# A change to a kernel

A Trainium2 kernel in Tile. Each change is traced through the code before it is run; then its result is given, and at the end why.

## The inputs

From the reference program:

~~~python
D_MODEL = 1024
BATCH = 1
SEQ = 1024
DEPTH = 1
SSD_D_INNER = 1024
SSD_HEAD_DIM = 64
SSD_HEADS = SSD_D_INNER // SSD_HEAD_DIM
SSD_GROUPS = 2
SSD_D_STATE = 128
SSD_CONV = 4
SSD_CHUNK = 128
SSD_CONV_DIM = SSD_D_INNER + 2 * SSD_GROUPS * SSD_D_STATE
SSD_NORM_EPS = 1e-5
DA_HEADS = 8
DA_HEAD_DIM = 64
DA_WIDTH = DA_HEADS * 2 * DA_HEAD_DIM
ROPE_THETA = 500000.0
ROPE_DIM = DA_HEAD_DIM // 4
Q_BLOCK = 128
SUBLN_EPS = 1e-5
D_FF = 2816
FFN_CONV = 3
N_BRANCH = 2
NORM_EPS = 1e-6
IN_SPLITS = (
    SSD_D_INNER,
    SSD_D_INNER + SSD_CONV_DIM,
    SSD_D_INNER + SSD_CONV_DIM + SSD_HEADS,
    SSD_D_INNER + SSD_CONV_DIM + SSD_HEADS + DA_WIDTH,
    SSD_D_INNER + SSD_CONV_DIM + SSD_HEADS + 2 * DA_WIDTH,
    SSD_D_INNER + SSD_CONV_DIM + SSD_HEADS + 3 * DA_WIDTH,
)
IN_WIDTH = SSD_D_INNER + SSD_CONV_DIM + SSD_HEADS + 3 * DA_WIDTH + N_BRANCH * D_MODEL
kernel_name = 'hybrid_ssd_diffattn_gated_convffn'
~~~

The reference program's inputs, by name, type and shape:

~~~text
x: float32 [1, 1024, 1024]
c: float32 [1, 1024]
w_ada: float32 [1, 1024, 6144]
b_ada: float32 [1, 6144]
pre_norm1_w: float32 [1, 1024]
w_in: float32 [1, 1024, 7696]
conv_ssd_w: float32 [1, 4, 1536]
conv_ssd_b: float32 [1, 1536]
dt_bias: float32 [1, 16]
a_log: float32 [1, 16]
d_skip: float32 [1, 16]
ssd_norm_w: float32 [1, 1024]
w_ssd_o: float32 [1, 1024, 1024]
lambda_q1: float32 [1, 64]
lambda_k1: float32 [1, 64]
lambda_q2: float32 [1, 64]
lambda_k2: float32 [1, 64]
subln_w: float32 [1, 128]
w_attn_o: float32 [1, 1024, 1024]
w_out: float32 [1, 1024, 1024]
post_norm1_w: float32 [1, 1024]
pre_norm2_w: float32 [1, 1024]
w_up: float32 [1, 1024, 5632]
conv_ffn_w: float32 [1, 3, 5632]
conv_ffn_b: float32 [1, 5632]
w_down: float32 [1, 2816, 1024]
post_norm2_w: float32 [1, 1024]
~~~

## The kernel

This version passes the check below. Parts that the changes do not touch are left out, as marked.

~~~python
import math
from collections import deque
from contextlib import ExitStack
import numpy as np
import concourse.bass as bass
import concourse.tile as tile
from concourse import mybir
from concourse._compat import with_exitstack
F32 = mybir.dt.float32
F32R = mybir.dt.float32r
AF = mybir.ActivationFunctionType
ALU = mybir.AluOpType
AX = mybir.AxisListType
P = 128
D = 1024
S = 1024
HALF = 512
KD = D // P
# ... lines 19 to 25 stand in the diff
NVEC = 269
R_DTB, R_AL, R_DS, R_LAM = 0, 16, 32, 48
NROW = 48 + 256
class Slots:
    def __init__(self, pool, n):
        self.pool = pool
        self.free_list = list(range(n))
        self.of = {}
    def get(self, name, dtype=F32, shape=(P, D)):
        k = self.free_list.pop(0)
        t = self.pool.tile(list(shape), dtype, tag=f"s{k}", name=name, bufs=1)
        self.of[id(t)] = (k, t)
        return t
    def take(self, old, *args):
        self.put(old)
        return self.get_last(*args)
    def get_last(self, *args):
        self.free_list.insert(0, self.free_list.pop())
        return self.get(*args)
    def put(self, *tiles):
        for t in tiles:
            k, _ = self.of.pop(id(t))
            self.free_list.append(k)
@with_exitstack
def kernel_body(ctx: ExitStack, tc: tile.TileContext, a: dict, out: bass.AP, dbg=None):
    nc = tc.nc
    V, A, G, T, SP = nc.vector, nc.scalar, nc.gpsimd, nc.tensor, nc.sync
    cp = ctx.enter_context(tc.tile_pool(name="cp", bufs=1))
    wp = ctx.enter_context(tc.tile_pool(name="wp", bufs=1))
    sp = ctx.enter_context(tc.tile_pool(name="sp", bufs=1))
    pp = ctx.enter_context(tc.tile_pool(name="pp", bufs=1, space=bass.MemoryType.PSUM))
    dp = ctx.enter_context(tc.tile_pool(name="dp", bufs=1, space=bass.MemoryType.DRAM))
    SL = Slots(sp, NSLOT)
    def const(name, shape, dtype=F32):
        return cp.tile(shape, dtype, tag=name, name=name)
# ... lines 61 to 64 left out
    def ps_wa(name):
        return pp.tile([P, HALF], F32, tag="wa", name=name, bufs=2)
    def ps_wb(name):
        return pp.tile([P, HALF], F32, tag="wb", name=name, bufs=1)
    def ps_wc(name):
        return pp.tile([P, HALF], F32, tag="wc", name=name, bufs=1)
    def split(hi, lo, raw):
        A.activation(hi, raw, AF.Copy)
        V.tensor_tensor(lo, raw, hi.bitcast(F32), op=ALU.subtract)
    def load_block(ap, name):
        raw = wp.tile([P, KD, P], F32, tag="wraw", name=f"{name}_raw", bufs=3)
        SP.dma_start(raw.rearrange("p k c -> p (k c)"), ap)
        hi = wp.tile([P, KD, P], F32R, tag="whi", name=f"{name}_hi", bufs=4)
        lo = wp.tile([P, KD, P], F32R, tag="wlo", name=f"{name}_lo", bufs=4)
        split(hi, lo, raw)
        return hi, lo
    def load_moving(src, k0, nk, c0, w, name):
        raw = wp.tile([P, nk, w], F32, tag="wraw", name=f"{name}_raw", bufs=3)
        SP.dma_start(raw, src[k0 * P : (k0 + nk) * P, c0 : c0 + w].rearrange("(k p) c -> p k c", p=P))
        hi = wp.tile([P, nk, w], F32R, tag="whi", name=f"{name}_hi", bufs=4)
        lo = wp.tile([P, nk, w], F32R, tag="wlo", name=f"{name}_lo", bufs=4)
        split(hi, lo, raw)
        return hi, lo
    def mm3(ps, pairs):
        n = len(pairs)
        for i, ((lh, ll), (rh, rl)) in enumerate(pairs):
            T.matmul(ps, lh, rh, start=(i == 0), stop=False)
            T.matmul(ps, lh, rl, start=False, stop=False)
            T.matmul(ps, ll, rh, start=False, stop=(i == n - 1))
    def block_half(ps, w, x, half):
        mm3(ps, [((w[0][:, k, :], w[1][:, k, :]), (x[k][half][:, 0, :], x[k][half][:, 1, :])) for k in range(KD)])
    def new_hl(name):
        return SL.get(name, F32R, (P, 2, HALF))
# ... lines 98 to 109 stand in the diff
    V.memset(nhalf, -0.5)
    def rstd_of(dst, ss, mean_scale, eps):
        V.tensor_scalar(dst, ss, mean_scale, eps, op0=ALU.mult, op1=ALU.add)
# ... lines 113 to 315 stand in the diff
    yd = [dp.tile([P, D], F32, tag=f"yd{i}", name=f"yd{i}") for i in range(8)]
    gsd = [dp.tile([P, S], F32, tag=f"gsd{j}", name=f"gsd{j}") for j in range(8)]
    gad = [dp.tile([P, S], F32, tag=f"gad{j}", name=f"gad{j}") for j in range(8)]
    msd = [dp.tile([P, S], F32, tag=f"msd{j}", name=f"msd{j}") for j in range(8)]
    atd = [dp.tile([P, S], F32, tag=f"atd{j}", name=f"atd{j}") for j in range(8)]
    x1d = [dp.tile([P, D], F32, tag=f"x1d{i}", name=f"x1d{i}") for i in range(8)]
# ... lines 322 to 329 left out
    rowd = [dp.tile([1, D], F32, tag=f"rowd{i}", name=f"rowd{i}") for i in range(4)]
    xcd = dp.tile([P, 8, KD, P], F32, tag="xcd", name="xcd")
    h12d = [dp.tile([P, S], F32, tag=f"h12d{k}", name=f"h12d{k}") for k in range(KH)]
    def store_qk(kind, b, hi, lo):
        hi, lo = hi.bitcast(F32), lo.bitcast(F32)
# ... lines 335 to 342 left out
                pieces.append((m, 16 + d0, r, n))
                r += n
        for m, d0, r, n in pieces:
            if kind == "w_q":
                SP.dma_start(qd[m][d0 : d0 + n, :], hi[r : r + n, :])
                SP.dma_start(qd[m][64 + d0 : 64 + d0 + n, :], lo[r : r + n, :])
# ... lines 349 to 355 stand in the diff
    thirds = ((0, 346), (346, 346), (692, 348))
    z_raw, wz = [], []
    def fetch_z(c0, wdt, kp):
        raw = zraw[:, :, :wdt] if kp == 3 else wp.tile([P, 2, wdt], F32, tag="wraw", name=f"wz{c0}_{kp}_raw", bufs=3)
        SP.dma_start(raw, a["w_zdt"][2 * kp * P : (2 * kp + 2) * P, c0 : c0 + wdt].rearrange("(k p) c -> p k c", p=P))
        return raw
    def split_z(c0, wdt, kp, raw):
        hi = wp.tile([P, 2, wdt], F32R, tag="whi", name=f"wz{c0}_{kp}_hi", bufs=4)
        lo = wp.tile([P, 2, wdt], F32R, tag="wlo", name=f"wz{c0}_{kp}_lo", bufs=4)
        split(hi, lo, raw)
# ... lines 366 to 368 left out
    def x_load():
        if not x_loads:
            return
        n, m = x_loads.pop(0)
        kind, i, j = pairs[m]
        src = {"gs": ("w_gate", "w_gate"), "xbc": ("w_xbc", "w_xbc"), "qk": ("w_q", "w_k")}[kind]["fv".index(n)]
        t = xw[n, m] = wp.tile([P, 2, KH, P], F32, tag="wraw", name=f"xw{n}{m}", bufs=3)
        SP.dma_start(t.rearrange("p h k c -> p (h k c)"), a[src][(i, j)["fv".index(n)]])
    def x_left(m, p):
# ... lines 378 to 380 left out
        if n == "t4":
            return xw["v", m][:, 1]
        i, j = {"t2": (0, 0), "t1": (0, 1), "t3": (1, 0), "b22": (1, 1)}[n]
        return sab[i][:, j]
    def x_split(m, p):
        i = 7 * m + p
        t = xhl[m, p] = wp.tile([P, 2, KH, P], F32R, tag=("whi", "wlo")[i % 2], name=f"xw{m}_{order[p][0]}", bufs=4)
        A.activation(t[:, 0], x_left(m, p), AF.Copy)
        V.tensor_tensor(t[:, 1], x_left(m, p), t[:, 0].bitcast(F32), op=ALU.subtract)
    def x_sum(m, i):
        if m >= len(pairs):
            return
        (a11, a12), (a21, a22) = [[xw[n, m][:, h] for h in range(2)] for n in "fv"]
        (s2, s1), (s3, s4) = [[t[:, h] for h in range(2)] for t in sab]
        o, x_, y_, op = ((s1, a21, a22, ALU.add), (s2, s1, a11, ALU.subtract), (s3, a11, a21, ALU.subtract), (s4, a12, s2, ALU.subtract))[i]
        V.tensor_tensor(o, x_, y_, op=op)
    def x_ahead(m, p):
        m, p = m + p // 7, p % 7
        if m < len(pairs):
            x_split(m, p)
            if p in (4, 6):
                x_load()
    def x_mms(m, p):
# ... lines 404 to 406 left out
        for k in range(KH):
            wh, wl = t[:, 0, k, :], t[:, 1, k, :]
            xh_, xl_ = HX[n][k][:, 0, :], HX[n][k][:, 1, :]
# ... lines 410 to 414 left out
    def ada_load():
        nonlocal n_ald
        if n_ald < 32:
            r, k = divmod(n_ald, KD)
            ada_of[n_ald] = adas[n_ald % len(adas)]
            SP.dma_start(ada_of[n_ald], a["w_ada"][k * P : (k + 1) * P, r * D : (r + 1) * D])
            n_ald += 1
    def ada_sum(load=True):
        nonlocal n_ada
        r, k = divmod(n_ada, KD)
        acc, src = accr[r % 2], ada_of.pop(n_ada)
        n_ada += 1
        if k == 0:
            V.tensor_scalar(acc, src, scl[:, 0:1], None, op0=ALU.mult)
        else:
            V.scalar_tensor_tensor(acc, src, scl[:, k : k + 1], acc, op0=ALU.mult, op1=ALU.add)
# ... lines 431 to 434 left out
    def post(m, step):
# ... lines 436 to 438 left out
        if kind == "gs":
            if step % 4 == 0:
                A.activation(c_, c_, AF.Tanh, scale=0.5)
                SP.dma_start(gsd[b], c_)
        elif kind == "qk":
            w_ = ("w_q", "w_k")[n]
            if step % 4 == 0:
                hi = u_of[m, n] = SL.get(f"xqh{n}", F32R)
                A.activation(hi, c_, AF.Copy, scale=qscale[w_])
            elif step % 4 == 1:
                hi, lo = u_of[m, n], SL.get(f"xql{n}", F32R)
                V.scalar_tensor_tensor(lo, c_, qscale[w_], hi.bitcast(F32), op0=ALU.mult, op1=ALU.subtract)
                store_qk(w_, b, hi, lo)
                SL.put(hi, lo)
        else:
            cw = vec[:, V_CW + 4 * b : V_CW + 4 * b + 4]
            d = step % 4 + 1
            if d == 1:
                u_of[m, n] = SL.get(f"xbcT{b}")
                A.activation(u_of[m, n], c_, AF.Identity, scale=cw[:, 3:4], bias=vec[:, V_CB + b : V_CB + b + 1])
# ... lines 459 to 461 left out
            else:
                A.activation(u, u, AF.Silu)
                if b < 8:
                    SP.dma_start(xcd[:, :, b, :], u.rearrange("p (c t) -> p c t", t=P))
                    SL.put(u)
                else:
# ... lines 468 to 556 stand in the diff
        singles = ExitStack()
        pmx = singles.enter_context(tc.tile_pool(name="pmx", bufs=1, space=bass.MemoryType.PSUM))
        def ps_x(i, name):
            return pmx.tile([P, HALF], F32, tag=f"x{i}", name=name, bufs=1)
        for m, (kind, *_) in enumerate(pairs):
            last = m == len(pairs) - 1
            cg, cv = cgv[m % 2]
            x_, z_ = (0, 2) if m % 2 else (1, 3)
            bank = xbank[m] = {"X": ps_x(x_, f"xx{m}"), "Z": ps_x(z_, f"xz{m}")}
# ... lines 566 to 571 left out
            for p in range(7):
                if p == 3:
                    bank["Y"] = ps_wa(f"xy{m}")
                x_mms(m, p)
                if p == 0:
                    if m > 0:
                        x_sum(m, 3)
                    x_ahead(m, 3)
                    if m > 0:
                        A.copy(cgv[(m - 1) % 2][1][:, :HALF], xbank[m - 1]["X"])
                elif p == 1:
                    A.copy(ev_[:, 0, :], bank["X"])
                    if m > 0:
                        x_sum(m, 2)
                    x_ahead(m, 4)
                elif p == 2:
                    V.tensor_tensor(cg[:, :HALF], bank["Z"], ev_[:, 0, :], op=ALU.add)
                    x_ahead(m, 5)
                elif p == 3:
                    A.copy(ev_[:, 1, :], bank["X"])
                    x_ahead(m, 6)
                elif p == 4:
                    A.copy(ev_[:, 0, :], bank["Y"])
                    x_ahead(m, 7)
                elif p == 5:
                    V.tensor_tensor(cv[:, HALF:], bank["X"], ev_[:, 0, :], op=ALU.add)
                    x_sum(m + 1, 0)
                    x_ahead(m, 8)
                else:
                    V.tensor_tensor(cg[:, HALF:], bank["Y"], ev_[:, 1, :], op=ALU.add)
                    x_sum(m + 1, 1)
# ... lines 603 to 609 left out
                if last:
                    SL.put(*HX[order[p][0]]) if order[p][0][0] == "t" else None
                    if p == 4:
                        for k in range(KH):
                            hT[k][1] = new_hl(f"b12_{k}")
                            SP.dma_start(hT[k][1].rearrange("p h t -> p (h t)").bitcast(F32), h12d[k])
# ... lines 616 to 620 left out
                    for _ in range(max(0, p - 4)):
                        wz.append(split_z(*thirds[0], len(wz), z_raw.pop(0)))
        m = len(pairs) - 1
        A.copy(cgv[m % 2][1][:, :HALF], xbank[m]["X"])
# ... lines 625 to 631 left out
    def down_sums(k):
        (b11, b12), (b21, b22) = [(t[:, 0, :], t[:, 1, :]) for t in wdr[k % 2]]
        t1, t2, t3, t4 = wds[0][:, 0, :], wds[0][:, 1, :], wds[1][:, 0, :], wds[1][:, 1, :]
        V.tensor_tensor(t1, b12, b11, op=ALU.subtract)
        yield
        V.tensor_tensor(t2, b22, t1, op=ALU.subtract)
        SP.dma_start(wtd["12"][:, k, :, :], wds[0])
        yield
        V.tensor_tensor(t3, b22, b12, op=ALU.subtract)
        yield
        V.tensor_tensor(t4, b21, t2, op=ALU.subtract)
# ... lines 643 to 659 left out
    aexp = const("aexp", [P, NH])
    CH = 8 * NH
    f = lambda t: t.rearrange("p c h -> p (c h)")
    def decays_a():
        t0 = f(sp0_)
        t1 = sp1_
        x_ = f(dtr)
# ... lines 667 to 670 left out
        V.tensor_scalar(t1, t0, 2.0, None, op0=ALU.add)
# ... lines 672 to 674 left out
        V.tensor_tensor(t0, t0, t1, op=ALU.mult)
        yield
        V.tensor_tensor(t1, t0, t0, op=ALU.mult)
# ... lines 678 to 686 left out
        V.tensor_tensor(dtf, dtf, t0, op=ALU.mult)
        yield
        V.scalar_tensor_tensor(dtf, x_, 0.0, dtf, op0=ALU.max, op1=ALU.add)
# ... lines 690 to 707 left out
    def decays_c():
        at_ = SL.get("acs", F32R)
        V.memset(acT.bitcast(F32), 0.0)
        for half in range(2):
            pt = ps_wa(f"acT_ps{half}")
# ... lines 713 to 717 left out
    def decays_d():
        src = acd.rearrange("(n h) (c l) -> n c h l", n=2, l=P)
# ... lines 720 to 731 left out
    def ada_row(r):
        g, acc = r + 2, accr[r % 2]
        br, nr = brow[0:1, :], nrow[0:1, :]
        for half in range(2):
# ... lines 736 to 745 left out
    with tc.manual_schedule(engines={EN.PE, EN.DVE, EN.Activation, EN.SP}):
# ... lines 747 to 805 left out
    vev = SL.get("vev", F32, (P, 2, HALF))
    SL.put(hi_t)
    GW = HALF
# ... lines 809 to 825 left out
        for _ in range(min(n, len(bg))):
# ... lines 827 to 834 left out
        raw = wp.tile([P, 2, HALF], F32, tag="wraw", name=f"wv{vh}_{kp}_raw", bufs=3)
        SP.dma_start(raw, a["w_v"][2 * kp * P : (2 * kp + 2) * P, vh * HALF : (vh + 1) * HALF].rearrange("(k p) c -> p k c", p=P))
        return raw
    def split_v(vh, kp, raw):
        hi = wp.tile([P, 2, HALF], F32R, tag="whi", name=f"wv{vh}_{kp}_hi", bufs=4)
        lo = wp.tile([P, 2, HALF], F32R, tag="wlo", name=f"wv{vh}_{kp}_lo", bufs=4)
# ... lines 841 to 843 left out
        def low(k):
            return lambda: V.tensor_tensor(lo[:, k], raw[:, k], hi[:, k].bitcast(F32), op=ALU.subtract)
# ... lines 846 to 885 left out
        for _ in range(n):
# ... lines 887 to 892 left out
    def chunk_in(u):
        c, g, tok, hs, gs, y = at_(u)
# ... lines 895 to 897 left out
        px, pc = pm[:, 0, :], pm[:, 1, :]
# ... lines 899 to 911 left out
    def chunk_decay(u):
        c, g, tok, hs, gs, y = at_(u)
# ... lines 914 to 922 left out
    def chunk_mask(u, b4):
        c, g, tok, hs, gs, y = at_(u)
        mv = M[g][:, 4 * b4 : 4 * b4 + 4, :]
        V.tensor_tensor(mv, mv, cbm[:, g : g + 1, :].broadcast_to([P, 4, P]), op=ALU.mult)
    def chunk_out(u, mask):
        c, g, tok, hs, gs, y = at_(u)
# ... lines 929 to 933 left out
        py = ps_wb(f"py{c}_{g}")
# ... lines 935 to 942 left out
    def chunk_state(u):
        c, g, tok, hs, gs, y = at_(u)
# ... lines 945 to 953 left out
    def chunk_norm(c):
        y = yt[c % 2]
        def square():
            for g in range(2):
                gs = slice(g * GW, (g + 1) * GW)
# ... lines 959 to 961 left out
        def scale():
            for g in range(2):
                gs = slice(g * GW, (g + 1) * GW)
# ... lines 965 to 985 left out
            seq_w[n] = wp.tile([P, KD, P], F32, tag="wraw", name=f"{kind}{b}_raw", bufs=3)
# ... lines 987 to 991 left out
    with tc.manual_schedule(engines={EN.PE, EN.DVE, EN.Activation, EN.SP}):
# ... lines 993 to 1004 left out
        V.reduce_sum(lams, lamt, axis=AX.X)
# ... lines 1006 to 1051 left out
        for dst, src in ((khi_, khd), (klo_, kld)):
# ... lines 1053 to 1060 left out
        ps = (ps_wa, ps_wb, ps_wa, ps_wc)[n_turn % 4](f"ytr{k}_{half}")
# ... lines 1062 to 1067 left out
    hi, lo = [SL.get(f"th{n}", F32R) for n in ("hi", "lo")]
# ... lines 1069 to 1074 left out
            seq_w[n] = [wp.tile([P, KD, P], F32R, tag=f"w{x_}", name=f"{seq[n][0]}{seq[n][1]}_{x_}", bufs=4) for x_ in ("hi", "lo")]
# ... lines 1076 to 1079 left out
        G.tensor_tensor(qf, qf, ropc, op=ALU.mult)
        V.tensor_tensor(sw, sw, rops, op=ALU.mult)
        V.tensor_tensor(qf, qf, sw, op=ALU.add)
        split(hi, lo, qf)
    turns = [((0, 1), (2, 3, 4)), ((5, 6, 7), ())] * 2
    with tc.manual_schedule(engines={EN.PE, EN.DVE, EN.Activation, EN.SP}):
# ... lines 1086 to 1145 left out
    blocks = [(kind, b) for b in (3, 4, 5) for kind in ("w_q", "w_k")] + [("ga", 0)]
# ... lines 1147 to 1153 left out
            raws[n] = wp.tile([P, KD, P], F32, tag="wraw", name=f"{kind}{j}_raw", bufs=3)
            SP.dma_start(raws[n].rearrange("p k c -> p (k c)"), a["w_gate"][8 + j] if kind == "ga" else a[kind][j])
    def split_later(n):
# ... lines 1157 to 1160 left out
        hi = wp.tile([P, KD, P], F32R, tag="whi", name=f"{kind}{j}_hi", bufs=4)
        lo = wp.tile([P, KD, P], F32R, tag="wlo", name=f"{kind}{j}_lo", bufs=4)
        splits[n] = hi, lo
        def part(k0):
            return lambda: V.tensor_tensor(lo[:, k0 : k0 + 4], raw[:, k0 : k0 + 4], hi[:, k0 : k0 + 4].bitcast(F32), op=ALU.subtract)
# ... lines 1166 to 1202 left out
    def load_heads(j):
        b = j % 2
        last = 2 + ((j + 1) * 96 - 1) // P
# ... lines 1206 to 1215 left out
        for _ in range(n):
# ... lines 1217 to 1269 left out
        at = aTs[0][:, (k0 // 4 + i) % 2]
# ... lines 1271 to 1275 left out
    def values(t, k0, at, nk):
        j, i = items[t]
        grp, qi = divmod(i, 4)
        if qi == 0 and k0 == 0:
            po_of[j, grp] = ps_wc(f"o{j}_{grp}").rearrange("p (q d) -> p q d", d=P)
        for k in range(nk):
            kt = k0 + k
            T.matmul(po_of[j, grp][:, qi, :], at[:, k, :], vt[j % 2][:, kt, :], start=(kt == 0), stop=(kt == i))
# ... lines 1284 to 1308 left out
        A.activation(oe, ptr, AF.Copy, scale=subw)
# ... lines 1310 to 1332 left out
            raw_ao[j] = wp.tile([P, KD, P], F32, tag="wraw", name=f"wao{j}_raw", bufs=3)
# ... lines 1334 to 1336 left out
            hi, lo = w_ao[j] = [wp.tile([P, KD, P], F32R, tag=f"w{n}", name=f"wao{j}_{n}", bufs=4) for n in ("hi", "lo")]
# ... lines 1338 to 1342 left out
    done = 0
    with tc.manual_schedule(engines={EN.PE, EN.DVE, EN.Activation, EN.Pool}):
        for _ in range(NFIRST - 6):
# ... lines 1346 to 1480 left out
    pm = ctx.enter_context(tc.tile_pool(name="pm", bufs=1, space=bass.MemoryType.PSUM))
# ... lines 1482 to 1493 left out
        for _ in range(n):
# ... lines 1495 to 1498 left out
            t = wt[kind, m] = wp.tile([P, 2, KH, P], F32, tag="wraw", name=f"wu{kind}{m}", bufs=3)
# ... lines 1500 to 1534 left out
    def w_sum(m, i):
# ... lines 1536 to 1539 left out
        o, x_, y_, op = ((s1, a21, a22, ALU.add), (s2, s1, a11, ALU.subtract), (s3, a11, a21, ALU.subtract), (s4, a12, s2, ALU.subtract))[i]
        V.tensor_tensor(o, x_, y_, op=op)
# ... lines 1542 to 1567 left out
        V.tensor_tensor(g_, g_, uv, op=ALU.mult)
# ... lines 1569 to 1574 left out
    def up_gsum(m, i):
# ... lines 1576 to 1578 left out
        o, x_, y_, op = ((s1, l21, l22, ALU.add), (s2, s1, l11, ALU.subtract), (s3, l11, l21, ALU.subtract), (s4, l12, s2, ALU.subtract))[i]
        V.tensor_tensor(o, x_, y_, op=op)
# ... lines 1581 to 1595 left out
        half, q = divmod(i, 4)
# ... lines 1597 to 1622 left out
        V.tensor_scalar(x1, tm, r_, None, op0=ALU.mult)
    part = lambda t, k: t[k // 2][:, k % 2, :]
    col = lambda k: dict(scale=a2c[:, k : k + 1], bias=sh2c[:, k : k + 1])
    def first_half(k):
        ps = ps_wa(f"h2tr{k}_0")
# ... lines 1628 to 1631 left out
        hr = part((hb1, hb2)[k // KH], kk)
# ... lines 1633 to 1639 left out
        ps = [ps_wa(f"h2tr{k}_1") if k % 2 == 0 else ps_wb(f"h2tr{k}_1"), ps_wa(f"h2tr{k + KH}_1") if k % 2 == 0 else ps_wc(f"h2tr{k + KH}_1")]
# ... lines 1641 to 1646 left out
    def low(n, k, src):
        V.tensor_tensor(HB[n][k][:, 1, :], part(src, k), HB[n][k][:, 0, :].bitcast(F32), op=ALU.subtract)
# ... lines 1649 to 1655 left out
        V.tensor_tensor(part(tbs, k), part(c22, k), part(r1s, k), op=ALU.subtract)
        high("t2", k, tbs)
    ev_of = lambda m, i: evs[m % 2][:, i, :]
    with tc.manual_schedule(engines={EN.PE, EN.DVE, EN.Activation, EN.Pool}):
        k0, k1 = range(KH), range(KH, KD)
        units = list(range(KD))
# ... lines 1662 to 1841 left out
        def left_part(p, kp):
# ... lines 1843 to 1852 left out
            src = gld[n] if n[0] == "a" else gld["s12" if n in ("s1", "s2") else "s34"][:, :, 1 - int(n[1]) % 2, :]
# ... lines 1854 to 1861 left out
            raw = wp.tile([P, 2, HALF], F32, tag="wraw", name=f"wd{n}_{kp}_raw", bufs=3)
# ... lines 1863 to 1899 left out
        for n, x_ in enumerate(early):
            convs[2 + (n + 3) // 7, (n + 3) % 7] = x_
        for m in range(2, NPAIR):
# ... lines 1903 to 1906 left out
            for p in range(2 if m == 2 else 0, 7):
# ... lines 1908 to 1940 left out
                for f_, *x_ in todo:
                    f_(*x_)
                if m == NPAIR - 1:
# ... lines 1944 to 1949 left out
                    elif p == 5:
                        wd[0] = right_part(0, 0)
        SL.put(*hls)
        dbank = {"X": [ps_wa("dx0"), ps_wa("dx1"), ps_wb("dx2"), ps_wc("dx3")], "Y": [ps_m(i, f"dy{i}") for i in range(4)]}
        m = NPAIR - 1
        A.copy(cgv[m % 2][1][:, :HALF], banks[m]["X"])
        rest = [[(up_conv, m, i)] for i in range(4)] + [[(up_conv, m, 4), (up_gsum, m, 0)], [(up_gsum, m, i) for i in range(1, 4)]]
        for kp in range(KP):
            for q in range(4):
# ... lines 1959 to 1961 left out
                elif q == 1 and kp + 2 < KP:
                    left_part(0, kp + 2)
                elif q == 2:
                    if kp < KP - 1:
                        left_part(1, kp)
                    for f_, *x_ in rest[kp]:
                        f_(*x_)
# ... lines 1969 to 1974 left out
    ssf = const("ssf", [P, 8, 2])
    rsf = const("rsf", [P, 8])
    SP.dma_start(g2r, rowd[3].broadcast_to([P, D]))
    def finish(i, ch, src, junk):
        csl = slice(ch * HALF, (ch + 1) * HALF)
        o = fo[i][:, csl]
        A.activation(junk, src, AF.Square, accum_out=ssf[:, i, ch : ch + 1])
        V.tensor_tensor(o, src, g2r[:, csl], op=ALU.mult)
    def write_out(i):
        r_ = rsf[:, i : i + 1]
        V.tensor_tensor(r_, ssf[:, i, 0:1], ssf[:, i, 1:2], op=ALU.add)
        rstd_of(r_, r_, 1.0 / D, 1e-6)
# ... lines 1987 to 1989 left out
    for p, (ln, rn, bk) in enumerate(downs):
        bank = dbank[bk]
        last = p == len(downs) - 1
        if p > 0:
            wd = {}
            n_k = KP - 3 if last else KP
# ... lines 1996 to 2001 left out
        for q in range(4):
            if rn == "b11" or rn == "t2":
                A.copy(e_of(0, q), bank[q])
            elif rn == "b21":
# ... lines 2006 to 2008 left out
            elif rn == "t1":
                A.copy(e_of(1, q), bank[q])
            elif rn == "t3":
                V.tensor_tensor(fo[4 + q][:, HALF:], bank[q], e_of(1, q), op=ALU.add)
                finish(4 + q, 1, fo[4 + q][:, HALF:], e_of(1, q))
            elif rn == "b22":
# ... lines 2015 to 2021 left out
def host_arrays(i):
    f = lambda n: np.ascontiguousarray(i[n])[0]
    blocks = lambda w: np.ascontiguousarray(
        w.reshape(8, 128, -1, 128).transpose(2, 1, 0, 3).reshape(w.shape[1] // 128, 128, 1024)
    )
    cols = lambda v: v.reshape(-1, 128).T
    w_in = f("w_in")
    z, xbc, dtc, q, k, v, gates = np.split(w_in, [1024, 2560, 2576, 3600, 4624, 5648], axis=1)
    heads = np.arange(1024).reshape(16, 64)
    rot_first = np.concatenate([heads[:, :16].ravel(), heads[:, 16:].ravel()])
    b_ada = f("b_ada")
    taps = lambda w: w.reshape(w.shape[0], -1, 128).transpose(2, 1, 0).reshape(128, -1)
    vec = np.concatenate(
        [cols(b_ada[:1024]), cols(b_ada[1024:2048]), cols(f("pre_norm1_w")), taps(f("conv_ssd_w")), cols(f("conv_ssd_b")),
         cols(f("ssd_norm_w")), cols(f("subln_w")), taps(f("conv_ffn_w")), cols(f("conv_ffn_b"))], axis=1)
    rows = np.concatenate([f("dt_bias"), f("a_log"), f("d_skip"), f("lambda_q1"), f("lambda_k1"), f("lambda_q2"), f("lambda_k2")])[None]
    norms = np.stack([f("post_norm1_w"), f("pre_norm2_w"), f("pre_norm2_w"), f("post_norm2_w")])
    s = np.arange(128)
    inv = np.power(np.float64(500000.0), -np.arange(0, 16, 2) / 16.0).astype(np.float32)
    ang = (np.arange(1024, dtype=np.float32)[:, None] * inv[None, :]).astype(np.float64)
    cs, sn = np.cos(ang).astype(np.float32).T, np.sin(ang).astype(np.float32).T
    ropc = np.tile(np.concatenate([cs, cs]), (8, 1))
    rops = np.tile(np.concatenate([-sn, sn]), (8, 1))
    return {
# ... lines 2046 to 2054 stand in the diff
        "norms": norms,
        "w_xbc": blocks(xbc),
        "w_zdt": np.ascontiguousarray(np.concatenate([dtc, z], axis=1)),
        "w_q": blocks(q[:, rot_first]),
        "w_k": blocks(k[:, rot_first]),
        "w_v": np.ascontiguousarray(v),
        "w_gate": blocks(gates),
        "w_ssd_o": blocks(f("w_ssd_o")),
        "w_attn_o": blocks(f("w_attn_o")),
        "w_out": f("w_out"),
        "w_up": blocks(f("w_up")),
        "w_down": f("w_down"),
        "ident": np.eye(128, dtype=np.float32),
        "tri": (s[:, None] <= s[None, :]).astype(np.float32),
        "maskneg": np.where(s[None, :] <= s[:, None], np.float32(0), np.float32(NEG)).astype(np.float32),
        "sel": ((s[:, None] // 32 == np.arange(16)[None, :] % 2) & (s[:, None] % 8 == np.arange(16)[None, :] // 2) & (s[:, None] % 32 < 16)).astype(np.float32),
# ... lines 2071 to 2073 left out
def kernel(**inputs):
# ... lines 2075 to 2083 left out
    return r.results[0]["out_0_dram"].reshape(1, 1024, 1024)
~~~

## The check

Each version is built for the chip and then run in the instruction-level simulator with its race detector on. The run must end, and the outputs must be finite and agree with the reference within bounds. A version can fail by a data race, a semaphore race, a deadlock, NaN or inf, wrong values, a read of memory that it has not written, or a refusal by the build. The simulator fills memory that was never written with NaN and refuses most reads of bytes that still belong to an earlier tile. Tile gives a tile its slot at its first write; tiles of one tag take their slots in the order in which the code first writes them, while other ready work may be reordered; a deadlock over slots is found when the kernel is built.

## Change 1, to the kernel above

~~~diff
--- before.py
+++ after.py
@@ -19,7 +19,7 @@
 NH = 16
 NFF = 22
 NSLOT = 43
-WARM = 44
+WARM1, WARM2, WARM3 = 8, 24, 8
 LAM_INIT = 0.8 - 0.6 * math.exp(-0.3 * 0)
 NEG = -1.0e30
 V_B1S, V_B1C, V_PN1, V_CW, V_CB, V_SN, V_SUB, V_FW, V_FB = 0, 8, 16, 24, 72, 84, 92, 93, 225
@@ -98,12 +98,16 @@
     def dump(name, ap):
         if dbg is not None and name in dbg:
             SP.dma_start(dbg[name], ap)
+    xts = [SL.get(f"xt{i}") for i in range(8)]
+    def load_x(i):
+        SP.dma_start(xts[i], a["x"][i * P : (i + 1) * P, :])
+    load_x(0)
     cT = const("cT", [P, KD])
     SP.dma_start(cT, a["cT"])
     ident = const("ident", [P, P])
     SP.dma_start(ident, a["ident"])
+    load_x(1)
     vec = const("vec", [P, NVEC])
-    SP.dma_start(vec, a["vec"])
     ones = const("ones", [P, P])
     V.memset(ones, 1.0)
     nhalf = const("nhalf", [P, 8])
@@ -113,203 +117,110 @@
         G.tensor_tensor(dst, dst, nhalf[:, : dst.shape[-1]], op=ALU.pow)
     scl = const("scl", [P, KD])
     A.activation(scl, cT, AF.Silu)
-    scl2 = const("scl2", [P, KD, 2])
-    V.tensor_copy(scl2, scl[:, :, None].broadcast_to([P, KD, 2]))
     hT = [[new_hl(f"hT{k}_{h}") for h in range(2)] for k in range(KD)]
     ss1 = const("ss1", [P, 8])
     rs1 = const("rs1", [P, 8])
-    xts = [SL.get(f"xt{i}") for i in range(8)]
-    junk = SL.get("junk0")
-    adat = [SL.get(f"adat{i}", F32, (P, 4, 2, P)) for i in range(6)]
-    acc0 = [SL.get(f"acc0_{i}", F32, (P, 2, 2, P)) for i in range(2)]
     diag = SL.get("diag", F32, (P, 8, P))
+    crow = SL.get("crow")
+    adat = [[SL.get(f"ada{s}{n}") for n in "ac"] for s in range(3)]
+    rrow = SL.get("rrow", F32, (P, 2, HALF))
+    raw3 = SL.get("wf3_raw", F32, (P, KD, P))
     KH = KD // 2
     hr = [[[SL.get(f"hr{r}{h}{i}", F32, (P, 2, HALF)) for i in range(2)] for h in range(2)] for r in range(2)]
+    junk_a = hr[1][1][0].rearrange("p k t -> p (k t)")
+    junk_v = hr[1][1][1].rearrange("p k t -> p (k t)")
     sh1 = const("sh1", [P, KD])
     a1 = const("a1", [P, KD])
-    def load_x(i):
-        SP.dma_start(xts[i], a["x"][i * P : (i + 1) * P, :])
-    def square_x(i):
-        A.activation(junk, xts[i], AF.Square, accum_out=ss1[:, i : i + 1])
-    def rstd_x(i):
-        rstd_of(rs1[:, i : i + 2], ss1[:, i : i + 2], 1.0 / D, 1e-6)
+    b1c1 = const("b1c1", [P, KD])
+    def load_mod(j, n):
+        SP.dma_start(adat[j % 3][n], a["w_ada1"][j, n])
+    xT = {}
+    def load_xT(k):
+        xT[k] = SL.take(xts[k - 1], f"xT{k}")
+        SP.dma_start(xT[k], a["xT"][k])
+    def square_act(i):
+        A.activation(junk_a, xts[i], AF.Square, accum_out=ss1[:, i : i + 1])
+    def dot(out, in0, in1, junk):
+        V.tensor_tensor_reduce(out=junk, in0=in0, in1=in1, scale=1.0, scalar=0.0, op0=ALU.mult, op1=ALU.add, accum_out=out)
+    def square_dve(i):
+        dot(ss1[:, i : i + 1], xts[i], xts[i], junk_v)
+    def rstd_x(half):
+        rstd_of(rs1[:, 4 * half : 4 * half + 4], ss1[:, 4 * half : 4 * half + 4], 1.0 / D, 1e-6)
     def diag_x(i):
         V.tensor_scalar(diag[:, i, :], ident, rs1[:, i : i + 1], None, op0=ALU.mult)
-    def wada(j, k):
-        return adat[(2 * j + k // 4) % 6][:, k % 4]
-    def load_mod(j):
-        for b in range(2):
-            SP.dma_start(adat[(2 * j + b) % 6].rearrange("p k g c -> p (k g c)"), a["w_ada1"][2 * j + b])
-    mps = {}
-    n_b = 0
-    def next_bank(name):
-        nonlocal n_b
-        n_b += 1
-        return (ps_wb, ps_wc)[n_b % 2](name)
-    def mod_pe(j):
-        mps[j] = next_bank(f"mod{j}")
-        for g in range(2):
-            for k in range(KD):
-                T.matmul(mps[j][:, 2 * g : 2 * g + 2], wada(j, k)[:, g, :], scl2[:, k, :], start=(k == 0), stop=(k == KD - 1))
-    def mod_sum(j, k):
-        acc = acc0[j % 2][:, k % 2]
-        if k < 2:
-            V.tensor_scalar(acc, wada(j, k), scl[:, k : k + 1], None, op0=ALU.mult)
-        else:
-            V.scalar_tensor_tensor(acc, wada(j, k), scl[:, k : k + 1], acc, op0=ALU.mult, op1=ALU.add)
-        if k == KD - 1:
-            V.tensor_tensor(acc0[j % 2][:, 0], acc0[j % 2][:, 0], acc, op=ALU.add)
-    def mod_cols(j):
-        mps[j] = next_bank(f"mod{j}")
-        for g in range(2):
-            T.matmul(mps[j][:, 2 * g : 2 * g + 2], acc0[j % 2][:, 0, g, :], ones[:, 0:2], start=True, stop=True)
+    def mod_dot(j, n):
+        t = adat[j % 3][n]
+        dot((sh1, a1)[n][:, j : j + 1], t, crow, t)
     def mod_end(j):
-        mp = mps[j]
-        V.tensor_tensor(sh1[:, j : j + 1], mp[:, 0:1], vec[:, V_B1S + j : V_B1S + j + 1], op=ALU.add)
-        V.tensor_tensor(a1[:, j : j + 1], mp[:, 2:3], vec[:, V_B1C + j : V_B1C + j + 1], op=ALU.add)
-        V.scalar_tensor_tensor(a1[:, j : j + 1], a1[:, j : j + 1], 1.0, vec[:, V_PN1 + j : V_PN1 + j + 1], op0=ALU.add, op1=ALU.mult)
-    def turn_x(k, half):
-        ps = next_bank(f"xtr{k}_{half}")
+        V.tensor_tensor(sh1[:, j : j + 1], sh1[:, j : j + 1], vec[:, V_B1S + j : V_B1S + j + 1], op=ALU.add)
+        V.scalar_tensor_tensor(a1[:, j : j + 1], a1[:, j : j + 1], b1c1[:, j : j + 1], vec[:, V_PN1 + j : V_PN1 + j + 1], op0=ALU.add, op1=ALU.mult)
+    def factors(half):
+        ps = ps_wc(f"rr{half}")
+        T.matmul(ps, ones, diag[:, 4 * half : 4 * half + 4, :], start=True, stop=True)
+        A.copy(rrow[:, half, :], ps)
+    def turn_x0(half):
+        ps = ps_wc(f"xtr{half}")
         for q in range(4):
-            i = 4 * half + q
-            T.matmul(ps[:, q * P : (q + 1) * P], xts[i][:, k * P : (k + 1) * P], diag[:, i, :], start=True, stop=True)
+            T.matmul(ps[:, q * P : (q + 1) * P], xts[4 * half + q][:, :P], diag[:, 4 * half + q, :], start=True, stop=True)
         return ps
-    def make_h(k, half, ps):
-        xh = hr[k // KH][half][k % KH // 2][:, k % 2, :]
-        hi, lo = hT[k][half][:, 0, :], hT[k][half][:, 1, :]
-        A.activation(xh, ps, AF.Identity, scale=a1[:, k : k + 1], bias=sh1[:, k : k + 1])
+    xh_of = lambda k, half: hr[k // KH][half][k % KH // 2][:, k % 2, :]
+    def scale_x(k, half, eng=None):
+        (eng or G).tensor_tensor(xh_of(k, half), xT[k][:, half * HALF : (half + 1) * HALF], rrow[:, half, :], op=ALU.mult)
+    def make_h(k, half, src=None):
+        xh, hi = xh_of(k, half), hT[k][half][:, 0, :]
+        A.activation(xh, xh if src is None else src, AF.Identity, scale=a1[:, k : k + 1], bias=sh1[:, k : k + 1])
         A.activation(hi, xh, AF.Copy)
-        return lambda: V.tensor_tensor(lo, xh, hi.bitcast(F32), op=ALU.subtract)
-    firsts = (("w_xbc", 0), ("w_xbc", 1), ("w_gate", 0))
-    raw0 = [wp.tile([P, KD, P], F32, tag="wraw", name=f"wf{b}_raw", bufs=3) for b in range(3)]
-    w0 = [[wp.tile([P, KD, P], F32R, tag=f"w{n}", name=f"wf{b}_{n}", bufs=4) for n in ("hi", "lo")] for b in range(3)]
+    def low_h(k, half):
+        V.tensor_tensor(hT[k][half][:, 1, :], xh_of(k, half), hT[k][half][:, 0, :].bitcast(F32), op=ALU.subtract)
+    NF = 4
+    firsts = (("w_xbc", 0), ("w_xbc", 1), ("w_gate", 0), ("w_gate", 1))
+    raw0 = [wp.tile([P, KD, P], F32, tag="wraw", name=f"wf{b}_raw", bufs=3) for b in range(3)] + [raw3]
+    w0 = [[wp.tile([P, KD, P], F32R, tag=f"w{n}", name=f"wf{b}_{n}", bufs=4) for n in ("hi", "lo")] for b in range(NF)]
     px0 = [ps_mm("xbc0"), ps_mm("xbc1")]
     pg0 = [ps_wa("gs0_0"), ps_wa("gs0_1")]
+    pg1 = [ps_wb("gs1_0"), None]
+    bank_of = lambda b, half: px0[b][:, half, :] if b < 2 else (pg0, pg1)[b - 2][half]
     def load_first(k0, k1):
         for b, (n, i) in enumerate(firsts):
             SP.dma_start(raw0[b][:, k0:k1, :].rearrange("p k c -> p (k c)"), a[n][i][:, k0 * P : k1 * P])
-    def first_high(b, k0, k1, on_act=True):
-        if on_act:
-            A.activation(w0[b][0][:, k0:k1], raw0[b][:, k0:k1], AF.Copy)
-        else:
-            V.tensor_copy(w0[b][0][:, k0:k1], raw0[b][:, k0:k1])
+    def first_high(b, k0, k1):
+        A.activation(w0[b][0][:, k0:k1], raw0[b][:, k0:k1], AF.Copy)
     def first_low(b, k0, k1):
         V.tensor_tensor(w0[b][1][:, k0:k1], raw0[b][:, k0:k1], w0[b][0][:, k0:k1].bitcast(F32), op=ALU.subtract)
-    def products(k, half):
-        for b in range(3):
-            o = px0[b][:, half, :] if b < 2 else pg0[half]
+    def products(k, half, blocks=range(NF)):
+        for b in blocks:
+            o = bank_of(b, half)
             wh, wl = w0[b][0][:, k, :], w0[b][1][:, k, :]
             xh_, xl_ = hT[k][half][:, 0, :], hT[k][half][:, 1, :]
             T.matmul(o, wh, xh_, start=(k == 0), stop=False)
             T.matmul(o, wl, xh_, start=False, stop=False)
             T.matmul(o, wh, xl_, start=False, stop=(k == KD - 1))
-    EN = mybir.EngineType
-    with tc.manual_schedule(engines={EN.PE, EN.DVE, EN.Activation, EN.SP}):
-        for i in range(4):
-            load_x(i)
-        load_mod(0)
-        load_first(0, 2)
-        load_mod(1)
-        load_x(4)
-        load_x(5)
-        load_mod(2)
-        load_first(2, 4)
-        load_x(6)
-        load_x(7)
-        for _ in range(WARM):
+    def warm(n):
+        for _ in range(n):
             T.matmul(pg0[1][:, :P], ones, ones, start=True, stop=True)
-        for i in (0, 2):
-            square_x(i)
-            square_x(i + 1)
-            rstd_x(i)
-        mod_pe(0)
-        load_mod(3)
-        load_first(4, 8)
-        for i in range(4):
-            diag_x(i)
-        first_high(0, 0, 2, False)
-        pt0 = turn_x(0, 0)
-        mod_end(0)
-        first_high(1, 0, 2)
-        first_low(0, 0, 2)
-        low = make_h(0, 0, pt0)
-        first_high(2, 0, 2)
-        first_low(1, 0, 2)
-        first_low(2, 0, 2)
-        low()
-        pt0 = turn_x(1, 0)
-        square_x(4)
-        mod_pe(1)
-        load_mod(4)
-        square_x(5)
-        mod_end(1)
-        products(0, 0)
-        low = make_h(1, 0, pt0)
-        rstd_x(4)
-        pt0 = turn_x(2, 0)
-        for k in range(KD):
-            mod_sum(2, k)
-            if k == 1:
-                low()
-        for b in range(3):
-            first_high(b, 2, 4)
-        products(1, 0)
-        mod_cols(2)
-        load_mod(5)
-        square_x(6)
-        for b in range(3):
-            first_low(b, 2, 4)
-        mod_end(2)
-        low = make_h(2, 0, pt0)
-        square_x(7)
-        rstd_x(6)
-        low()
-        sums = [(j, k) for j in range(3, KD) for k in range(KD)]
-        for i in range(4, 8):
-            diag_x(i)
-        units = [(k, 1) for k in range(3)] + [(k, h) for k in range(3, KD) for h in range(2)]
-        last, done_before = (2, 0), None
-        for n, u in enumerate(units):
-            pt0 = turn_x(*u)
-            low = make_h(*u, pt0)
-            done, ready = None, done_before
-            for m in range(4):
-                if m == 2 and ready is not None:
-                    mod_end(ready)
-                if not sums:
-                    continue
-                j, k = sums.pop(0)
-                mod_sum(j, k)
-                if k == KD - 1:
-                    done = j
-                    if j + 3 < KD:
-                        load_mod(j + 3)
-            low()
-            if n == 0:
-                for b in range(3):
-                    first_high(b, 4, 8)
-            elif n < 4:
-                first_low(n - 1, 4, 8)
-            products(*last)
-            last = u
-            if done is not None:
-                mod_cols(done)
-            done_before = done
-        products(*last)
-        SL.put(junk, diag, *adat, *acc0, *xts)
+    gw = {}
+    def gate_load(j):
+        gw[j] = wp.tile([P, KD, P], F32, tag="wraw", name=f"wgs{j}_raw", bufs=3)
+        SP.dma_start(gw[j].rearrange("p k c -> p (k c)"), a["w_gate"][j])
+    def gate_split(j, own=False):
+        if own:
+            hi, lo = [SL.get(f"wgs{j}_{n}", F32R, (P, KD, P)) for n in ("hi", "lo")]
+        else:
+            hi, lo = [wp.tile([P, KD, P], F32R, tag=f"w{n}", name=f"wgs{j}_{n}", bufs=4) for n in ("hi", "lo")]
+        split(hi, lo, gw[j])
+        gw[j] = hi, lo
+    (r11, r12), (r21, r22) = hr
+    def sub(o, x_, y_, k, eng=None):
+        (eng or V).tensor_tensor(part(o, k), part(x_, k), part(y_, k), op=ALU.subtract)
     order = (("b11", "X"), ("b21", "Z"), ("t2", "X"), ("t1", "Y"), ("t3", "X"), ("b22", "Y"), ("t4", "X"))
     pairs = [("gs", 4, 5), ("gs", 6, 7), ("qk", 2, 2)] + [("xbc", b, b + 1) for b in range(2, 12, 2)]
     HX = {"b11": [hT[k][0] for k in range(KH)], "b21": [hT[k + KH][0] for k in range(KH)], "b22": [hT[k + KH][1] for k in range(KH)]}
     b12 = [hT[k][1] for k in range(KH)]
     qscale = {"w_q": 0.125, "w_k": 1.0}
     rows = const("rows", [P, NROW])
-    SP.dma_start(rows, a["rows"].broadcast_to([P, NROW]))
     tri = const("tri", [P, P])
-    SP.dma_start(tri, a["tri"])
     maskneg = const("maskneg", [P, P])
-    SP.dma_start(maskneg, a["maskneg"])
     selr = const("selr", [P, NH])
-    SP.dma_start(selr, a["sel"])
     sel = const("sel_r", [P, NH], F32R)
     zd = [dp.tile([P, D], F32, tag=f"zd{i}", name=f"zd{i}") for i in range(8)]
     vd = [dp.tile([P, D], F32, tag=f"vd{i}", name=f"vd{i}") for i in range(8)]
@@ -349,7 +260,7 @@
             else:
                 SP.dma_start(khd[m][d0 : d0 + n, :], hi[r : r + n, :])
                 SP.dma_start(kld[m][d0 : d0 + n, :], lo[r : r + n, :])
-    def gate_out(ps, half, dst):
+    def gate_out(ps, half, dst, vev):
         e = vev[:, half, :]
         A.activation(e, ps, AF.Tanh, scale=0.5)
         SP.dma_start(dst[:, half * HALF : (half + 1) * HALF], e)
@@ -468,89 +379,196 @@
                     xbcT[b] = u
     steps_at = {"gs": {0: (0,), 1: (4,)}, "qk": {0: (0, 1), 2: (4, 5)}, "xbc": {0: (0,), 1: (1,), 2: (2,), 3: (4,), 4: (3, 5), 5: (6,), 6: (7,)}}
     part = lambda t, k: t[k // 2][:, k % 2, :]
+    def gate_half(j, half):
+        ps = ps_wa(f"gs{j}_{half}")
+        block_half(ps, gw[j], hT, half)
+        return ps
+    def hi_of(n, k, src):
+        A.activation(HX[n][k][:, 0, :], part(src, k), AF.Copy)
+    def lo_of(n, k, src):
+        V.tensor_tensor(HX[n][k][:, 1, :], part(src, k), HX[n][k][:, 0, :].bitcast(F32), op=ALU.subtract)
+    EN = mybir.EngineType
     with tc.manual_schedule(engines={EN.PE, EN.DVE, EN.Activation, EN.SP}):
+        load_x(2)
+        load_x(3)
+        load_mod(0, 0)
+        load_mod(0, 1)
+        SP.dma_start(vec, a["vec"])
+        load_first(0, 2)
+        for i in range(4, 8):
+            load_x(i)
+        load_mod(1, 0)
+        load_mod(1, 1)
+        warm(WARM1)
+        dg = diag
+        V.tensor_tensor(dg, ident[:, None, :].broadcast_to([P, KD, P]), scl[:, :, None].broadcast_to([P, KD, P]), op=ALU.mult)
+        pc = [ps_wc("crow0"), ps_wb("crow1")]
+        for n in range(2):
+            T.matmul(pc[n], ones, dg[:, 4 * n : 4 * n + 4, :], start=True, stop=True)
+        square_act(0)
+        A.copy(crow[:, :HALF], pc[0])
+        V.tensor_copy(crow[:, HALF:], pc[1])
+        pg1[0] = ps_wb("gs1_0")
+        warm(WARM2)
+        square_dve(1)
+        square_act(2)
+        square_dve(3)
+        rstd_x(0)
+        mod_dot(0, 0)
+        for i in range(4):
+            diag_x(i)
+        pt = turn_x0(0)
+        warm(WARM3)
+        mod_dot(0, 1)
+        V.tensor_scalar(b1c1, vec[:, V_B1C : V_B1C + KD], 1.0, None, op0=ALU.add)
+        mod_end(0)
+        load_xT(1)
+        load_mod(2, 0)
+        load_mod(2, 1)
+        load_xT(2)
+        load_first(2, 4)
+        load_mod(3, 0)
+        load_mod(3, 1)
+        load_xT(3)
+        first_high(0, 0, 2)
+        make_h(0, 0, pt)
+        factors(0)
+        for b in range(1, NF):
+            first_high(b, 0, 2)
+        for b in range(2):
+            first_low(b, 0, 2)
+        low_h(0, 0)
+        for b in range(2, NF):
+            first_low(b, 0, 2)
+        products(0, 0)
+        square_act(4)
+        square_dve(5)
+        square_act(6)
+        square_dve(7)
+        rstd_x(1)
+        mod_dot(1, 0)
+        for i in range(4, 8):
+            diag_x(i)
+        pt = turn_x0(1)
+        factors(1)
+        make_h(0, 1, pt)
+        mod_dot(1, 1)
+        mod_end(1)
+        low_h(0, 1)
+        pg1[1] = ps_wc("gs1_1")
+        products(0, 1)
+        load_first(4, 8)
+        load_mod(4, 0)
+        load_mod(4, 1)
+        load_xT(4)
+        units = [(k, h) for k in range(1, KD) for h in range(2)]
+        scale_x(1, 0, V)
+        scale_x(1, 1)
+        scale_x(2, 0)
+        for n, (k, half) in enumerate(units):
+            if n + 3 < len(units):
+                scale_x(*units[n + 3])
+            make_h(k, half)
+            low_h(k, half)
+            if n == 1:
+                for b in range(NF):
+                    first_high(b, 2, 4)
+                    first_low(b, 2, 4)
+            if n in (2, 3, 4, 5):
+                first_high(n - 2, 4, 8)
+                first_low(n - 2, 4, 8)
+            if k + 1 < KD:
+                mod_dot(k + 1, half)
+                if half:
+                    mod_end(k + 1)
+            if n == 9:
+                SL.put(xts[7], xT.pop(1))
+                gate_split(2, True)
+            if n == 12:
+                SL.put(*[xT.pop(j) for j in (2, 3, 4, 5)])
+                HX["t2"] = [new_hl(f"xt2_{j}") for j in range(KH)]
+                for j in (0, 1):
+                    sub(r22, r22, r12, j)
+                    hi_of("t2", j, r22)
+            if n == 13:
+                SL.put(xT.pop(6), crow)
+                vev = SL.get("vev", F32, (P, 2, HALF))
+                gate_out(pg0[0], 0, gsd[0], vev)
+                sub(r22, r22, r12, 2)
+                hi_of("t2", 2, r22)
+                lo_of("t2", 0, r22)
+                lo_of("t2", 1, r22)
+            products(k, half)
+            if half and k + 4 < KD:
+                j = k + 4
+                load_mod(j, 0)
+                load_mod(j, 1)
+                load_xT(j)
+            if n in (6, 7):
+                gate_load(n - 4)
+            if n == 8:
+                for j in range(KH):
+                    SP.dma_start(h12d[j], b12[j].rearrange("p h t -> p (h t)").bitcast(F32))
+            if 9 <= n < 13:
+                sub(r12, r12, r11, n - 9, G)
+            if n == 11:
+                x_load()
+        SP.dma_start(rows, a["rows"].broadcast_to([P, NROW]))
+        SP.dma_start(tri, a["tri"])
+        SP.dma_start(maskneg, a["maskneg"])
+        SP.dma_start(selr, a["sel"])
         V.tensor_copy(sel, selr)
-        vev = SL.get("vev", F32, (P, 2, HALF))
+        x_load()
+        SL.put(diag, *[t for p_ in adat for t in p_], rrow, raw3, *xT.values())
+        vev1 = SL.get("vev1", F32, (P, 2, HALF))
         cgv = [None, [SL.get(f"xc{n}1") for n in "gv"]]
-        for n in ("t2", "t1", "t3", "t4"):
-            HX[n] = [new_hl(f"x{n}_{k}") for k in range(KH)]
-        gw = {}
-        def gate_load(j):
-            gw[j] = wp.tile([P, KD, P], F32, tag="wraw", name=f"wgs{j}_raw", bufs=3)
-            SP.dma_start(gw[j].rearrange("p k c -> p (k c)"), a["w_gate"][j])
-        def gate_split(j):
-            hi, lo = [wp.tile([P, KD, P], F32R, tag=f"w{n}", name=f"wgs{j}_{n}", bufs=4) for n in ("hi", "lo")]
-            split(hi, lo, gw[j])
-            gw[j] = hi, lo
-        def gate_half(j, half):
-            ps = ps_wa(f"gs{j}_{half}")
-            block_half(ps, gw[j], hT, half)
-            return ps
-        def hi_of(n, k, src):
-            A.activation(HX[n][k][:, 0, :], part(src, k), AF.Copy)
-        def lo_of(n, k, src):
-            V.tensor_tensor(HX[n][k][:, 1, :], part(src, k), HX[n][k][:, 0, :].bitcast(F32), op=ALU.subtract)
-        def sub(o, x_, y_, k):
-            V.tensor_tensor(part(o, k), part(x_, k), part(y_, k), op=ALU.subtract)
-        (r11, r12), (r21, r22) = hr
-        for j in range(1, 4):
-            gate_load(j)
-        for k in range(KH):
-            SP.dma_start(h12d[k], b12[k].rearrange("p h t -> p (h t)").bitcast(F32))
-        gate_split(1)
-        for half in range(2):
-            gate_out(pg0[half], half, gsd[0])
+        sub(r22, r22, r12, 3)
+        pg = gate_half(2, 0)
+        gate_out(pg0[1], 1, gsd[0], vev)
         for n in range(2):
             for half in range(2):
                 A.copy(cgv[1][n][:, half * HALF : (half + 1) * HALF], px0[n][:, half, :])
-        x_load()
-        pg = gate_half(1, 0)
         for k in range(KH):
-            sub(r12, r12, r11, k)
-            sub(r22, r22, r12, k)
-            hi_of("t2", k, r22)
-            if k > 0:
-                lo_of("t2", k - 1, r22)
-        gate_out(pg, 0, gsd[1])
-        gate_split(2)
+            sub(r11, r22, r11, k, G)
+        hi_of("t2", 3, r22)
+        lo_of("t2", 2, r22)
         lo_of("t2", 3, r22)
-        pg = gate_half(1, 1)
+        for half in range(2):
+            gate_out(pg1[half], half, gsd[1], vev1)
+        for n in ("t1", "t3"):
+            HX[n] = [new_hl(f"x{n}_{k}") for k in range(KH)]
+        pg_ = gate_half(2, 1)
+        gate_out(pg, 0, gsd[2], vev)
+        gate_split(3)
         x_load()
         for k in range(KH):
+            sub(r21, r21, r22, k, G)
             hi_of("t1", k, r12)
-            sub(r11, r22, r11, k)
             lo_of("t1", k, r12)
-        gate_out(pg, 1, gsd[1])
         SL.put(*r12)
         sab = [SL.get(f"xsab{i}", F32, (P, 2, KH, P)) for i in range(2)]
-        for half in range(2):
-            pg = gate_half(2, half)
-            if half == 0:
-                for k in range(KH):
-                    sub(r21, r21, r22, k)
-                    hi_of("t3", k, r11)
-                gate_split(3)
-            else:
-                for k in range(KH):
-                    lo_of("t3", k, r11)
-                    hi_of("t4", k, r21)
-            gate_out(pg, half, gsd[2])
-        x_load()
+        SL.put(*gw[2], vev1)
+        HX["t4"] = [new_hl(f"xt4_{k}") for k in range(KH)]
+        pg = gate_half(3, 0)
+        gate_out(pg_, 1, gsd[2], vev)
+        for k in range(KH):
+            hi_of("t3", k, r11)
+            lo_of("t3", k, r11)
+        x_split(0, 0)
+        x_split(0, 1)
+        pg_ = gate_half(3, 1)
+        gate_out(pg, 0, gsd[3], vev)
+        for i in range(4):
+            x_sum(0, i)
+        for k in range(KH):
+            hi_of("t4", k, r21)
+        x_split(0, 2)
+        for k in range(KH):
+            lo_of("t4", k, r21)
+        gate_out(pg_, 1, gsd[3], vev)
         SL.put(*r22, *r11)
         evs_x = [SL.get(f"xevs{i}", F32, (P, 2, HALF)) for i in range(2)]
         cgv[0] = [SL.get(f"xc{n}0") for n in "gv"]
-        for half in range(2):
-            pg = gate_half(3, half)
-            if half == 0:
-                for k in range(KH):
-                    lo_of("t4", k, r21)
-                x_split(0, 0)
-                x_split(0, 1)
-            else:
-                for i in range(4):
-                    x_sum(0, i)
-                x_split(0, 2)
-            gate_out(pg, half, gsd[3])
         SL.put(vev, *r21, *b12)
         accr = [SL.get(f"accr{i}") for i in range(2)]
         pairs_of_banks.close()
@@ -2046,9 +2064,8 @@
         "x": np.ascontiguousarray(i["x"])[0],
         "cT": np.ascontiguousarray(np.ascontiguousarray(i["c"])[0].reshape(8, 128).T),
         "w_ada": np.ascontiguousarray(f("w_ada")[:, 2048:]),
-        "w_ada1": np.ascontiguousarray(
-            f("w_ada")[:, :2048].reshape(2, 4, 128, 2, 8, 128).transpose(4, 0, 2, 1, 3, 5)
-        ).reshape(16, 128, 1024),
+        "w_ada1": np.ascontiguousarray(f("w_ada")[:, :2048].reshape(1024, 2, 8, 128).transpose(2, 1, 3, 0)),
+        "xT": np.ascontiguousarray(np.ascontiguousarray(i["x"])[0].T).reshape(8, 128, 1024),
         "b_ada": b_ada[None],
         "vec": np.ascontiguousarray(vec),
         "rows": rows,
~~~

### Trace

1. Diff in order.
 - `WARM` becomes `WARM1, WARM2, WARM3`.
 - `xts` is taken earlier; x loads 0 and 1 go out early; the `vec` load moves.
 - The prologue is rewritten: `scl2`, `junk`, `acc0` go. New slots are `crow`, `rrow` and `raw3`; `adat` keeps six; `load_xT` reuses the slots of `xts`. New helpers include `dot`, `factors`, `turn_x0` and `scale_x`. `firsts` grows to four, with a fourth `whi`/`wlo` pair and the banks `pg1`.
 - The loads of `rows`, `tri`, `maskneg`, `selr` move into the schedule.
 - `gate_out` gains a `vev` argument.
 - Two manual schedules become one, with banks wa, wb, wc and the pair banks `px0`; the gate and difference work is interleaved.
 - The host's `w_ada1` changes layout and `xT` is added.

2. Slot count. `xts` 8, `hT` 16, `diag` 1, `crow` 1, `adat` 6, `rrow` 1, `raw3` 1, `hr` 8: 42 of `NSLOT = 43`. Does `free_list.pop(0)` ever meet an empty list? `load_xT` puts `xts[k-1]` and takes that same slot back, so one stays free. At n=9, `SL.put(xts[7], xT.pop(1))` gives 3, and `gate_split(2, True)` takes 2, leaving 1. At n=12 four are put and four taken. At n=13 two are put and `vev` taken, leaving 2. After the loop `diag`, six `adat`, `rrow`, `raw3` and xT[7] add 10, giving 12. `vev1` and two `xc` leave 9; t1 and t3 leave 1; `*r12` gives 3; `sab` leaves 1; `*gw[2], vev1` gives 4; t4 leaves 0. Then `*r22, *r11` give 4, taken by `evs_x` and `cgv[0]`. The list is never overdrawn.

3. Reuse of `xts` by `xT`. `load_xT(1)` to `(3)` stand after `pt = turn_x0(0)`, which reads `xts[0..3]`; the squares of those tiles stand earlier still. `load_xT(5)` to `(7)` come inside the unit loop, after `turn_x0(1)`. Each reader is written before the tile that displaces it, so the release can be formed.

4. Weight tags. `wraw` has 3 buffers: `wf0..2`, then gate 2 at n=6, gate 3 at n=7, then an `x_load` at n=11. The last reads of `raw0[0..2]` are `first_high`/`first_low` at n=2, 3, 4, before those loads. The next `x_load` follows the split of gate 2 at n=9, and the third follows `gate_split(3)`. For `whi`/`wlo`, four `w0` pairs fill all four slots; `gate_split(3)` stands after the last `products(7, 1)`. No tile there waits for a later instruction on its own queue.

5. Host layout. `w_ada1` is reshaped to (1024, 2, 8, 128) and transposed to (8, 2, 128, 1024). `a["w_ada1"][j, n]` is then [128 columns, 1024 contraction], and `dot` against `crow`, the 1024 values of `scl` on every partition, yields one column per partition. For `crow`, `dg[p, k, c] = ident[p, c] * scl[p, k]`, and the product with `ones` gives `scl[c, k]` at index k*128+c, the matching order. `b1c1` adds the 1 once. The algebra agrees.

6. PSUM, first trips. wb: `pg1[0]` is first made by `ps_wb("gs1_0")` but replaced before any write, so that object takes no slot. `crow1` is written and read by `V.tensor_copy(crow[:, HALF:], pc[1])`, and only then the new `gs1_0` is written by `products(0, 0)`; `bank_of` looks the list up at call time. wb closes.

7. wc, with `bufs=1`, in order of first write: `crow0`, `xtr0`, `rr0`, `xtr1`, `rr1`, `gs1_1`. `crow0` is read by `A.copy(crow[:, :HALF], pc[0])`, written before `turn_x0(0)`. For half 0 the code reads `make_h(0, 0, pt)` and then `factors(0)`. So the Activation queue has the read of `xtr0` first, then `A.copy(rrow[:, 0, :], ps)` from `rr0`. The PE write of `rr0` waits for the release of `xtr0`, which `make_h` supplies. Half 0 goes through.

8. Half 1. Is its order the same? The lines are `pt = turn_x0(1)`, `factors(1)`, `make_h(0, 1, pt)`. `turn_x0` does `ps = ps_wc(f"xtr{half}")`, and `factors` does `ps = ps_wc(f"rr{half}")`, so both claim the single wc bank. `xtr1` is written by four matmuls. `factors(1)` then issues the matmul into `rr1`, whose first write needs the slot of `xtr1`. The last reader of `xtr1` is `A.activation(xh, src, AF.Identity, ...)` inside `make_h(0, 1, pt)`, since `src` is `pt`.

9. Where does that reader stand? In program order on Activation, `A.copy(rrow[:, 1, :], ps)` of `factors(1)` comes before it. The whole stretch is under `with tc.manual_schedule(engines={EN.PE, EN.DVE, EN.Activation, EN.SP})`, so PE and Activation follow the written order. The Trainium skill states that the ScalarE queue is strict FIFO. The chain:
 - `A.copy` of `rr1` waits for the PE matmul into `rr1`;
 - that matmul waits for the release of `xtr1`;
 - the release waits for `make_h(0, 1)` on Activation;
 - `make_h(0, 1)` stands behind `A.copy`.
The cycle has no exit.

10. Could another line break it? A second wc bank would, but `ps_wc` fixes `bufs=1`, so `rr1` has nowhere else to go. The other banks are not of tag wc: wa holds `pg0`, wb holds `pg1[0]`, and `px0` comes from other storage. Could the read of `xtr1` move ahead? It needs `a1` and `sh1` column 0, ready since `mod_end(0)`, but only a scheduler free to reorder Activation could advance it, and Activation is among the manually ordered engines. The cycle stands.

11. Remaining places, briefly. GpSimd's new operands (`xT`, `rrow`, `hr`) are all in SBUF; only VectorE and ScalarE read PSUM. `sub(r12, r12, r11, n - 9, G)` at n=9 to 12 follows the units (k < 4, both halves) that made those rows, and r22 for j=0, 1 at n=12 uses rows from k=4, 5, finished by n=9. `vec` is loaded before its first readers, and `rows` and `selr` before `V.tensor_copy(sel, selr)`. `x_split(0, 0)` and `(0, 1)` precede `x_sum(0, i)`, as before.

12. Forecast: a deadlock over the wc bank in half 1 is expected, with `rr1` wanting the bank of `xtr1` while the reader of `xtr1` is queued behind the reader of `rr1`. It depends on no timing and would be found at the build's slot assignment, before any value could be compared. The one reservation is how strictly the manual schedule keeps Activation's order.

Verdict before the run: it deadlocks (chance of passing: 6 in 100).

### Result

The version deadlocked.

~~~text
DeadlockException: Deadlock detected!
Tile rr1_423 (needed by I-424, InstMatmult from kernel.py::159) is waiting for a slot of tag 'wc' of pool 'pp' (bufs=1); all of that tag's slots are held by xtr1_418.
Tile ws2_0_9010 (needed by I-9012, InstDMACopy from kernel.py::1437) is waiting for a slot of tag 's8' of pool 'sp' (bufs=1); all of that tag's slots are held by hT0_0_93.
If the tiles on a line above must be live at the same time, raise bufs= for their tag or give some of them another tag.
  line 2098, in kernel: with tile.TileContext(nc) as tc:
~~~

## Trying a fix

Steps 8 and 9 found this fault: `rr1_423` waits for tag 'wc' (bufs=1), held by `xtr1_418`, whose reader is queued behind the copy of `rr1`. The repair puts that reader first, as half 0 does. The 's8' line, `ws2_0_9010` against `hT0_0_93`, looks like a consequence.

~~~diff
--- before.py
+++ after.py
@@ -451,6 +451,6 @@
             diag_x(i)
         pt = turn_x0(1)
+        make_h(0, 1, pt)
         factors(1)
-        make_h(0, 1, pt)
         mod_dot(1, 1)
         mod_end(1)
~~~

With `make_h(0, 1, pt)` first, Activation reads `xtr1` before it needs `rr1`; the bank is released, `rr1` is written and copied to `rrow`, and `gs1_1` follows. Column 0 of `a1` and `sh1` is ready since `mod_end(0)`, and `rrow` half 1 is first read by the later `scale_x(1, 1)`. No tile or slot is added. The remaining risk is a second fault hidden behind the deadlock, in the rewritten gate section or in lines left out; the printed slots balance. Chance of passing: 85 in 100.

The patched version passed the check.

The run confirms the cause and that this order lets the whole check through; the patched version was not run on a chip. The patch cures the fault. It gives up only the written order of half 1, which cannot be built with one `wc` slot: the copy into `rrow[:, 1, :]` now stands behind the two activations of `make_h(0, 1, pt)`. Another order that the printed lines allow, and that was not run, is `factors(1)` before `pt = turn_x0(1)`. Calling the 's8' wait a consequence rested partly on left-out lines; the pass agrees with it.

## Why change 1 failed

The rule that decides is that a tag with `bufs=1` has one slot, so the next tile's first write waits for the last reader of the tile before it. It comes from the code, and the build reported it. Under `tc.manual_schedule` the written order on Activation also binds, so that reader cannot be moved ahead. Half 0 was protected because `make_h(0, 0, pt)` stands before `factors(0)`.

On a chip. The build stops while the instructions are being ordered, so no program exists and nothing reaches a chip.

The trace in hindsight. The forecast of a deadlock was right. Steps 8 and 9 decided it and hold, as does the order of the `wc` tiles in step 7.

The slot count of step 2 recounts to 42 of 43, then 12 after the loop and 0 after t4.

Step 10's "`px0` comes from other storage" rests on left-out lines, since `ps_mm` is not printed; `bufs=1` on `wc` decides without it. The two results together settle the reservation of step 12: Activation kept its written order, and exchanging two lines let the patched version pass. The message's second wait, on `s8`, was not foreseen.

To carry over. Where a tile must take the slot of an earlier tile of its tag and a manual schedule fixes the engines' order, check that no use of the earlier tile stands behind an instruction that waits, directly or through another engine, for the later tile's first write. With `bufs=1` the earlier tile is always the one just before. Check every repetition of the pattern and not only the first.
